# A change to a kernel

A Trainium2 kernel in raw Bass. Each change is traced through the code before it is run; then its result is given, and at the end why.

## The inputs

From the reference program:

~~~python
D_MODEL = 1024
BATCH = 1
SEQ = 512
DEPTH = 1
DEC_BATCH = 1
DEC_SEQ = 1024
PAST_LEN = 128
N_MEM = 256
GRID_W = 64
HEAD_DIM = 64
D_MIX = D_MODEL
D_SGU = D_MIX // 2
SGU_HEADS = D_SGU // HEAD_DIM
D_NA = D_MIX - D_SGU
NA_HEADS = D_NA // HEAD_DIM
D_IN = 2 * D_SGU + 3 * D_NA
CHUNK = 128
NA_KH_MAX = 8
NA_KW = 16
NA_QCOLS = 16
NA_KCOLS = 2 * NA_KW
N_COL_BLOCKS = GRID_W // NA_QCOLS
XA_HEADS = 4
XA_HEAD_DIM = 128
D_XA = XA_HEADS * XA_HEAD_DIM
N_GROUPS = 4
EXPERTS_PER_GROUP = 8
N_EXPERTS = N_GROUPS * EXPERTS_PER_GROUP
TOP_K_IN_GROUP = 2
D_EXPERT = 128
EPS = 1e-6
kernel_name = 'hymba_gmlp_natten_hmoe_encoder'
_drawn_inputs = setup_inputs
def setup_inputs(seed: int = 0) -> dict:
    key = jax.random.key(seed)
    ks = jax.random.split(key, 32)
    nrm = lambda k, shape, s: jax.random.normal(k, shape, jnp.float32) * s
    gain = lambda k, shape: 1.0 + 0.02 * jax.random.normal(k, shape, jnp.float32)
    L = DEPTH
    return {
        'x_prompt': nrm(ks[0], (BATCH, SEQ, D_MODEL), 1.0),
        'x_sample': nrm(ks[1], (DEC_BATCH, DEC_SEQ, D_MODEL), 1.0),
        'mem_prompt': nrm(ks[2], (BATCH, N_MEM, D_MODEL), 1.0),
        'mem_sample': nrm(ks[3], (DEC_BATCH, N_MEM, D_MODEL), 1.0),
        'g_mix': gain(ks[4], (L, D_MODEL)),
        'w_in': nrm(ks[5], (L, D_MODEL, D_IN), D_MODEL ** -0.5),
        'g_sgu_v': gain(ks[6], (L, D_SGU)),
        'sgu_w': nrm(ks[7], (L, SGU_HEADS, CHUNK, CHUNK), CHUNK ** -0.5),
        'sgu_b': 1.0 + nrm(ks[8], (L, SGU_HEADS, CHUNK), 0.02),
        'na_rpb': nrm(ks[9], (L, NA_HEADS, 2 * NA_KH_MAX - 1, 2 * NA_KW - 1), 0.1),
        'g_out_a': gain(ks[10], (L, D_SGU)),
        'g_out_b': gain(ks[11], (L, D_NA)),
        'w_out': nrm(ks[12], (L, D_MIX, D_MODEL), D_MIX ** -0.5),
        'g_xattn': gain(ks[13], (L, D_MODEL)),
        'g_mem': gain(ks[14], (L, D_MODEL)),
        'w_xq': nrm(ks[15], (L, D_MODEL, D_XA), D_MODEL ** -0.5),
        'w_xkv': nrm(ks[16], (L, D_MODEL, 2 * D_XA), D_MODEL ** -0.5),
        'w_xo': nrm(ks[17], (L, D_XA, D_MODEL), D_XA ** -0.5),
        'g_moe': gain(ks[18], (L, D_MODEL)),
        'w_router_group': nrm(ks[19], (L, D_MODEL, N_GROUPS), D_MODEL ** -0.5),
        'w_router_expert': nrm(ks[20], (L, D_MODEL, N_EXPERTS), D_MODEL ** -0.5),
        'w_exp_gate': nrm(ks[21], (L, N_EXPERTS, D_MODEL, D_EXPERT), D_MODEL ** -0.5),
        'w_exp_up': nrm(ks[22], (L, N_EXPERTS, D_MODEL, D_EXPERT), D_MODEL ** -0.5),
        'w_exp_down': nrm(ks[23], (L, N_EXPERTS, D_EXPERT, D_MODEL), D_EXPERT ** -0.5),
        'g_final': gain(ks[24], (D_MODEL,)),
    }
def setup_inputs(seed=0):
    import zlib
    import numpy as np
    out = dict(_drawn_inputs(seed))
    spreads = {}
    factors = {'g_sgu_v': 3.302,
     'sgu_b': 3.382,
     'g_out_a': 2.897,
     'g_out_b': 2.825,
     'g_xattn': 8.0,
     'g_mem': 5.429,
     'g_final': 8.114,
     'g_moe': 8.0}
    for name, (base, spread) in spreads.items():
        noise = np.random.default_rng([zlib.crc32(name.encode()), seed]).standard_normal(out[name].shape)
        drawn = base * np.exp(spread * noise) if base else spread * noise
        out[name] = __import__('jax').numpy.asarray(drawn.astype(out[name].dtype))
    for name, factor in factors.items():
        out[name] = (out[name] * factor).astype(out[name].dtype)
    return out
~~~

## The kernel

This version passes the check below. Parts that the changes do not touch are left out, as marked.

~~~python
import concourse.bass as bass
from concourse import mybir
from contextlib import ExitStack
F32 = mybir.dt.float32
F32R = mybir.dt.float32r
I32 = mybir.dt.int32
ALU = mybir.AluOpType
ACT = mybir.ActivationFunctionType
AX = mybir.AxisListType.X
P = 128
D = 1024
KT = D // P
SEQ_P, SEQ_S = 512, 1024
T = SEQ_P + SEQ_S
NT = T // P
CH = 512
NCH = T // CH
N_MEM = 256
HALF = 512
NH = 8
HD = 64
NPAIR = NH // 2
GW = 64
KC = 32
QC = 16
QROWS = 4
GTOK = QROWS * GW
NKG = T // GTOK
KREL = 12
XH = 4
NG, EPG = 4, 8
NE = NG * EPG
FE = 128
# ... lines 34 to 40 left out
NOVER = (2 * T + NE * (P - 1)) // P - NE
NOVER += 4 - NOVER % 4
NBLK = NE + NOVER
RING = 8
def hymba_encoder(nc, a, y_prompt, y_sample):
    ctx = ExitStack()
    with ctx:
# ... lines 48 to 52 left out
        def at(kb, *shape, dt=F32):
            used[0] += 1
            base = nc.sbuf_base + (-nc.sbuf_base) % 32
            return nc.alloc_sbuf_tensor_at(f"at_{kb}_{used[0]}".replace(".", "_"), [P, *shape], dt, offset=base + int(kb * 1024))[:]
        bank = [ctx.enter_context(nc.psum_tensor(f"bank{i}", [P, 512], F32)) for i in range(8)]
        def dram(name, shape, dt=F32):
            return nc.dram_tensor(name, shape, dt, kind="Internal").ap()
        y_mix = dram("y_mix", [T, 2 * HALF])
# ... lines 61 to 63 left out
        y_exp = dram("y_exp", [NBLK * P, D])
# ... lines 65 to 99 left out
        qk = at(144, NH, T)
        vals = at(0, NKG * 4, HALF)
        q_diag = [at(132 + 2 * j, 4, 2, QROWS, QC) for j in range(2)]
        na_o = [at(136 + j, 4, HD) for j in range(2)]
        na_p = [at(138 + 3 * j, 2, KREL * KC) for j in range(2)]
        na_pT = [at(194 + 3 * j, 2, KREL * KC) for j in range(2)]
        H = at(0, NT, D)
        w_out = [at(48 + 16 * n, KT, HALF) for n in range(2)]
        w_out_hi = [at(kb, KT, HALF, dt=F32R) for kb in (80, 128)]
        w_out_lo = [at(48 + 16 * n, KT, HALF, dt=F32R) for n in range(2)]
        y_cat = [at(96 + 4 * j, D) for j in range(2)]
        x_res = [at(104 + 4 * j, D) for j in range(2)]
# ... lines 112 to 121 stand in the diff
        w_xq = at(80, KT, HALF)
        w_xo = at(144, XH, D)
        w_xo_hi = at(176, XH, D, dt=F32R)
        w_xo_lo = at(144, XH, D, dt=F32R)
        h_T = at(48, KT, CH)
        q_x = [at(160, XH, CH), at(96 + 24, XH, CH)]
        p_x = [at(72 + 2 * n, 2, N_MEM) for n in range(4)]
        pT_x = at(96, XH, 2, CH)
        o_hi, o_lo = at(64, XH, CH, dt=F32R), at(112, XH, CH, dt=F32R)
        r_T = [at(168 + 4 * j, KT, P) for j in range(2)]
        w_rt = at(202, KT, NG + NE)
        logit = at(203.25, NT, NG + NE)
# ... lines 134 to 137 left out
        zeros = at(206.5, 256)
# ... lines 139 to 153 left out
        before = at(184.25, P)
# ... lines 155 to 178 left out
        vals_here = [sem(f"vals_here_{n}") for n in range(NKG // 2)]
        v_stored, ya_stored = pair("v_stored"), pair("ya_stored")
        na_stored = pair("na_stored")
        const_made, ident_made, fill_made, bias_neg = (sem(n) for n in ("const_made", "ident_made", "fill_made", "bias_neg"))
# ... lines 183 to 190 left out
        hi_made, lo_made = sem("hi_made"), sem("lo_made")
        diag_zero, diag_ready, s_done, s_biased, s_min, p_exp, s_rcp = (
            sem(n) for n in ("diag_zero", "diag_ready", "s_done", "s_biased", "s_min", "p_exp", "s_rcp"))
        pt_done, pt_evac_s, pt_evac_v, o_done, o_evac = (
            sem(n) for n in ("pt_done", "pt_evac_s", "pt_evac_v", "o_done", "o_evac"))
        w_out_here, w_xkv_here, w_xq_here, w_xo_here, w_rt_here = (sem(n) for n in ("w_out_here", "w_xkv_here", "w_xq_here", "w_xo_here", "w_rt_here"))
        y_here, xr_here = pair("y_here"), pair("xr_here")
        yb_ready, yt_done = pair("yb_ready"), pair("yt_done")
        yT_evac, wo_done, h_added = sem("yT_evac"), sem("wo_done"), pair("h_added")
        mem_here = pair("mem_here")
        n_sq, n_eps, n_rs, n_ready, nt_done, nt_evac = (sem(n) for n in ("n_sq", "n_eps", "n_rs", "n_ready", "nt_done", "nt_evac"))
# ... lines 202 to 205 left out
        route, route_exp, exp_done, chosen, route_const, count_done, slot_ready = (
            sem(n) for n in ("route", "route_exp", "exp_done", "chosen", "route_const", "count_done", "slot_ready"))
# ... lines 208 to 213 left out
        y_sent, all_sent, unused_filled = pair("y_sent"), sem("all_sent"), sem("unused_filled")
        f_add, f_out = sem("f_add"), sem("f_out")
        yg_here, out_sent = pair("yg_here"), pair("out_sent")
        TPC = CH // P
        norms = [("mem", n) for n in range(4)] + [("h", t) for t in range(NT)] + [("moe", t) for t in range(NT)]
        groups = []
        stages = []
        def mm(*group):
            stages.append(("mm", len(groups)))
            groups.append(group)
        def T_of(*norm):
            stages.append(("T", norms.index(norm)))
        def interleave(*lists):
            longest = max(len(calls) for calls in lists)
            for n in range(longest):
                for calls in lists:
                    for m in range(n * len(calls) // longest, (n + 1) * len(calls) // longest):
                        calls[m][0](*calls[m][1:])
        def routing_of(tiles):
            calls = [(T_of, "moe", tiles[0])]
            for t, nxt in zip(tiles, tiles[1:]):
                calls += [(mm, "route", t), (T_of, "moe", nxt)]
            return calls + [(mm, "route", tiles[-1])]
        def S(n):
            stages.append(("S", n))
        def PT(n):
            stages.append(("PT", n))
        for n in range(4):
            T_of("mem", n)
        interleave([(mm, "k_mem", h) for h in range(XH)] + [(mm, "v_mem", n) for n in range(4)],
                   [(T_of, "h", n) for n in range(TPC)])
# ... lines 245 to 286 stand in the diff
            sq_at[n] = place["T", n - 2] + 1
        for n in range(1, len(norms)):
            pre_at[n] = place["T", n - 1]
        for n, (kind, t) in enumerate(norms):
            if kind == "moe":
                after = place["mm", groups.index(("xo", t, 1))] + 1
# ... lines 293 to 296 left out
        for k, st in enumerate(stages):
            order += [("sq", n) for n in range(len(norms)) if sq_at[n] == k]
# ... lines 299 to 324 left out
        NSTEP = 2 * NKG
        def na_steps():
            return [(2 * g + n, g, (2 * n, 2 * n + 1)) for g in range(NKG) for n in range(2)]
        def is_first(i, j):
            return isinstance(i, int) and i == 0 and j == 0
        W_UVV_PLACE = {1: 0, 0: 2, 2: 3}
        def split_x(t):
            return 1 if isinstance(t, int) and t == 0 else 3 + t
        def split_xT(n):
            return 3 + NT + (0 if n == 0 else n + 1)
        def split_w_qk(i, j):
            if is_first(i, j):
                return split_xT(0) + 1
            return 3 + NT + NCH + 2 * i + j
        def split_w_out(n):
            return 3 + NT + NCH + NH + n
        def split_y(t):
            return 3 + NT + NCH + NH + 2 + t
        SPLIT_W_XO = split_y(NT)
        def split_o(c, h):
            return SPLIT_W_XO + 1 + XH * c + h
        def make_hi(act, place, hi, x):
            nc.scalar.activation(hi, x, ACT.Copy).then_inc(hi_made, 1)
        def make_lo(dve, place, lo, x, hi):
            dve.wait_ge(hi_made, place + 1)
            nc.vector.tensor_tensor(lo, x, hi.bitcast(F32), ALU.subtract).then_inc(lo_made, 1)
        def split_products(out, terms):
            for k, (w_hi, w_lo, x_hi, x_lo) in enumerate(terms):
# ... lines 353 to 356 left out
        def first_then_loop(eng, n, body):
            body(0)
            with eng.Fori(1, n) as i:
                body(i)
        def tiles(eng, body, pairs=NT // 2):
# ... lines 362 to 377 left out
        def _(sp):
# ... lines 379 to 382 left out
            sp.dma_start(w_uvv[1], w_in[:, :, HALF:2 * HALF]).then_inc(w_in_here[1], 16)
# ... lines 384 to 391 left out
            sp.dma_start(w_uvv[0], w_in[:, :, 0:HALF]).then_inc(w_in_here[0], 16)
            sp.dma_start(w_uvv[2], w_in[:, :, 4 * HALF:5 * HALF]).then_inc(w_in_here[2], 16)
            rpb = a["na_rpb"][0]
            sp.wait_ge(fill_made, 1)
            sp.dma_start(pad_t[0:NH * 15, 39:55], rpb.rearrange("h r c -> (h r) c")[:, 7:23]).then_inc(pad_here, 16)
            sp.wait_ge(pad_here, 16)
            sp.dma_start(rpb_pad, pad_t[0:NH * 15, :]).then_inc(pad_here, 16)
            sp.wait_ge(pad_here, 32)
            sp.wait_ge(fill_made, 2)
            pad = rpb_pad.rearrange("(h r) c -> h r c", r=15)
            spread = 0
            for qc in range(QC):
                dst = bias_src[qc:P:QC]
# ... lines 405 to 415 left out
            def channel_tiles(i):
                for j in range(2):
                    sp.wait_ge(qk_done[j], i)
                    sp.dma_start(w_qk[j], w_in[:, :, bass.ds(2 * HALF + (2 * i + j) * P, P)]).then_inc(w_qk_here[j], 16)
            def spread_bias(h):
                for qr in range(QROWS):
                    p0 = (h % 2) * HD + qr * QC
                    src = bias_src[h * QC:(h + 1) * QC]
                    sp.dma_start(na_bias[p0:p0 + QC, h // 2], src[:, :, 3 - qr:15 - qr]).then_inc(bias_here, 16)
                    sp.dma_start(na_bias_row[p0:p0 + QC, h // 2, :, qr:qr + 8], src[:, :, 3:11]).then_inc(bias_here, 16)
            sp.wait_ge(att_done, NT)
            channel_tiles(0)
            sp.wait_ge(bias_neg, 2)
            for h in range(NH // 2):
                spread_bias(h)
            channel_tiles(1)
            for h in range(NH // 2, NH):
# ... lines 433 to 442 stand in the diff
            for g in range(NKG):
                rows = v_att[g * GTOK:(g + 1) * GTOK].rearrange("(r c) n -> r c n", c=GW)
                for n in range(4):
                    sp.dma_start(vals[:, 4 * g + n], rows[:, COL_START[n]:COL_START[n] + KC]).then_inc(vals_here[g // 2], 16)
# ... lines 447 to 477 stand in the diff
                for j in range(2):
# ... lines 479 to 487 stand in the diff
                one = slice(e, e + 1) if isinstance(e, int) else bass.ds(e, 1)
                sp.dma_start(w_gu[n][:, 0], a["w_exp_gate"][0, one].rearrange("e (k p) f -> p (e k) f", p=P)).then_inc(w_e_here[n], 16)
                sp.dma_start(w_gu[n][:, 1], a["w_exp_up"][0, one].rearrange("e (k p) f -> p (e k) f", p=P)).then_inc(w_e_here[n], 16)
# ... lines 491 to 496 stand in the diff
                sp.wait_ge(n_ready, n + 1)
                sp.dma_start(xn_moe[t * P:(t + 1) * P], hs[n % 2]).then_inc(xn_stored[n % 2], 16)
                if t == TPC - 1:
                    sp.wait_ge(mm_done, n_groups["q", NCH - 1, XH - 1] + 1)
# ... lines 501 to 505 left out
            with sp.Fori(0, NE // RING - 1) as r:
# ... lines 507 to 514 left out
            for t in range(NT):
# ... lines 516 to 519 left out
                for n in range(2):
                    sp.dma_start(y[2 * (t % 2) + n], out_st[t % 2][n * HD:(n + 1) * HD]).then_inc(out_sent[t % 2], 16)
# ... lines 522 to 525 left out
        def _(pool):
# ... lines 527 to 541 left out
            def load_x(rows, i, j):
                pool.wait_ge(xt_done[j], i)
                pool.dma_start(x_in[j], rows).then_inc(x_here[j], 16)
# ... lines 545 to 576 left out
            def head_pair(hp):
                for g in range(NKG):
                    pool.wait_ge(s_done, 2 * (NSTEP * hp + max(2 * g - 2, 0)))
                    for half in range(2):
                        rows = slice(half * HD, (half + 1) * HD)
                        q = qk[rows, hp, g * GTOK:(g + 1) * GTOK].rearrange("p (r n c) -> p n r c", n=4, c=QC)
                        pool.tensor_copy(q_diag[g % 2][rows, :, half], q).then_inc(diag_ready, 1)
# ... lines 584 to 632 left out
        def _(act):
# ... lines 634 to 659 left out
            def tile_work(i, j, last):
# ... lines 661 to 680 left out
                act.dma_start(v_att[bass.ds(t * P, P)], v_st[j]).then_inc(v_stored[j], 16)
# ... lines 682 to 689 left out
                for r in range(2):
                    dst = y_mix[bass.ds(i * GTOK, GTOK), 0:HALF].rearrange("(n r c) d -> n r c d", n=4, r=QROWS)
                    act.dma_start(dst[:, 2 * j + r], y_an[j][r * GW:(r + 1) * GW]).then_inc(ya_stored[j], 16)
# ... lines 693 to 697 left out
            for j in range(2):
                act.wait_ge(ya_stored[j], 16 * 2 * NT // 2)
# ... lines 700 to 710 left out
            def head_pair(hp):
                base = NSTEP * hp
                def exps(s):
                    width = len(NA_GROUPS[s // 2][0]) * P
                    act.wait_ge(s_min, base + s + 1)
                    for n in range(2):
                        p = na_p[s % 2][:, n, 0:width]
                        nc.scalar.activation(p, p, ACT.Exp, bias=na_st[:, 2 * (s % 2) + n:2 * (s % 2) + n + 1], scale=-1.0,
                                             accum_out=na_st[:, 4 + 2 * (s % 2) + n:5 + 2 * (s % 2) + n]).then_inc(p_exp, 1)
                def evac_pT(s):
                    width = len(NA_GROUPS[s // 2][0]) * P
                    act.wait_ge(pt_done, base + s + 1)
                    act.wait_ge(o_done, base + s - 1 if s >= 1 else base)
                    nc.scalar.activation(na_pT[s % 2][:, 0, 0:width], bank[4][:, 0:width], ACT.Copy).then_inc(pt_evac_s, 1)
                for s in range(NSTEP + 1):
                    if s < NSTEP:
# ... lines 727 to 737 stand in the diff
                nc.scalar.activation(yb_junk, y_cat[j][:, HALF:], ACT.Square, scale=HALF ** -0.5,
                                     accum_out=ms[:, j:j + 1]).then_inc(x_sq[j], 1)
            def split_y_tile(i, j):
                t = 2 * i + j
                act.wait_ge(yT_evac, 2 * (t + 1))
# ... lines 743 to 748 stand in the diff
            def out_tile(i, j, last, last_pair):
                if not last_pair:
                    square_y(i + 1, j)
                if not last:
                    split_y_tile(*((i, 1) if j == 0 else (i + 1, 0)))
# ... lines 754 to 764 stand in the diff
                    eng.wait_ge(mm_evac, n_groups["xo", t, 1] + 1)
            act.wait_ge(x_sq[1], NT)
            for what, n in order:
                if what == "sq":
                    wait_source(act, n)
                    if n >= 2:
                        act.wait_ge(nt_done, n - 1)
                    stored = (n - n_norms["moe", 0]) // 2
                    if stored > 0:
                        act.wait_ge(xn_stored[n % 2], 16 * stored)
                    nc.scalar.activation(hs[n % 2], source(n), ACT.Square, scale=D ** -0.5,
# ... lines 776 to 792 left out
                elif what == "PT":
                    c, t, hp = n // 8, (n % 8) // 2, n % 2
                    act.wait_ge(ptx_done, n + 1)
                    if n % 8 == 0 and c > 0:
                        act.wait_ge(mm_done, n_groups["o", c - 1, XH - 1] + 1)
# ... lines 798 to 803 left out
            def expert(b, half, n, r):
# ... lines 805 to 807 left out
                act.wait_ge(y_sent[n % 2], 16 * half)
                nc.scalar.activation(y_st[n % 2][:, 0:HALF], bank[5][:], ACT.Copy).then_inc(y_evac_s, 1)
                act.wait_ge(y_evac_s, b + 1)
                act.wait_ge(y_evac_v, b + 1)
                act.dma_start(y_exp[bass.ds(b * P, P)], y_st[n % 2]).then_inc(y_sent[n % 2], 16)
            expert_blocks(act, expert)
            act.wait_ge(table_ready, 1)
            act.wait_ge(unused_filled, 16 * NOVER)
            overflow_blocks(act, expert)
            used = act.value_load(over_n[0:1, 0:1], min_val=0, max_val=NOVER)
            act.wait_ge(y_sent[0], 16 * (NE // 2) + 16 * ((used + 1) // 2))
            act.wait_ge(y_sent[1], 16 * (NE // 2) + 16 * (used // 2))
# ... lines 820 to 828 left out
        def _(dve):
            nc.vector.memset(pad_t, MASKED).then_inc(fill_made, 1)
            nc.vector.memset(bias_src, MASKED).then_inc(fill_made, 1)
            nc.vector.memset(zeros, 0.0).then_inc(fill_made, 1)
# ... lines 833 to 861 left out
            def tile_work(i, j, last):
# ... lines 863 to 876 left out
                nc.vector.tensor_tensor(mixed.rearrange("p (h d) -> p h d", h=NH), bank[5][:].rearrange("p (h d) -> p h d", h=NH),
                                        sgu_b.unsqueeze(2).to_broadcast([P, NH, HD]), ALU.add).then_inc(mix_bias, 1)
# ... lines 879 to 883 left out
                dve.wait_ge(ya_stored[j], 32 * i)
# ... lines 885 to 889 left out
            for j in range(2):
                dve.wait_ge(ya_stored[j], 16 * 2 * NT // 2)
# ... lines 892 to 903 left out
            dve.wait_ge(bias_here, 16 * 3 * QC + 16 * 2 * NH * QROWS)
            def head_pair(hp):
                base = NSTEP * hp
                def scores(s):
                    keys, first, row_masked = NA_GROUPS[s // 2]
                    width = len(keys) * P
                    kind = s % 2
                    bias = (na_bias_row if row_masked else na_bias)[:, hp, kind:kind + 2, first:first + width // KC]
                    for n in range(2):
                        dve.wait_ge(s_done, 2 * (base + s) + n + 1)
                        if n == 0:
                            dve.wait_ge(pt_done, base + s - 1 if s >= 1 else base)
                        nc.vector.scalar_tensor_tensor(
                            na_p[s % 2][:, n, 0:width].rearrange("p (r c) -> p r c", c=KC),
                            bank[2 * (s % 2) + n][:, 0:width].rearrange("p (r c) -> p r c", c=KC), -NA_SCALE,
                            bias[:, n], ALU.mult, ALU.add).then_inc(s_biased, 1)
                    dve.wait_ge(s_biased, 2 * (base + s + 1))
                    nc.vector.tensor_reduce(na_st[:, 2 * (s % 2):2 * (s % 2) + 2], na_p[s % 2][:, :, 0:width], AX, ALU.min).then_inc(s_min, 1)
                def evac_pT(s):
                    width = len(NA_GROUPS[s // 2][0]) * P
                    dve.wait_ge(p_exp, 2 * (base + s + 1))
                    dve.wait_ge(o_evac, 2 * (base + s - 1) if s >= 1 else 2 * base)
                    nc.vector.reciprocal(na_st[:, 8 + 2 * (s % 2):10 + 2 * (s % 2)], na_st[:, 4 + 2 * (s % 2):6 + 2 * (s % 2)]).then_inc(s_rcp, 1)
                    dve.wait_ge(pt_done, base + s + 1)
                    dve.wait_ge(o_done, base + s - 1 if s >= 1 else base)
                    nc.vector.tensor_copy(na_pT[s % 2][:, 1, 0:width], bank[5][:, 0:width]).then_inc(pt_evac_v, 1)
                def evac_o(s):
                    g = s // 2
                    dve.wait_ge(o_done, base + s + 1)
                    dve.wait_ge(s_rcp, base + s + 1)
                    if s % 2 == 0:
                        dve.wait_ge(na_stored[g % 2], 32 * (3 * hp + g // 2))
                    for half in range(2):
                        rows = slice(half * HD, (half + 1) * HD)
                        o = bank[6 + s % 2][rows, 0:2 * P].rearrange("p (n d) -> p n d", n=2)[:, :, half * HD:(half + 1) * HD]
                        r = na_st[rows, 8 + 2 * (s % 2):10 + 2 * (s % 2)].unsqueeze(2).to_broadcast([HD, 2, HD])
                        nc.vector.tensor_tensor(na_o[g % 2][rows, 2 * (s % 2):2 * (s % 2) + 2], o, r, ALU.mult).then_inc(o_evac, 1)
                for s in range(NSTEP + 2):
                    if s < NSTEP:
                        scores(s)
                    if 1 <= s <= NSTEP:
# ... lines 945 to 954 stand in the diff
            def gain_evac(dst, n, gain, done):
                g = gain[:, 4 * n:4 * n + 4].unsqueeze(2).to_broadcast([P, 4, P])
                nc.vector.tensor_tensor(dst, bank[n][:].rearrange("p (k t) -> p k t", k=4), g, ALU.mult).then_inc(done, 1)
            def evac_yT(i, j):
                dve.wait_ge(yt_done[j], i + 1)
                if not is_first(i, j):
                    dve.wait_ge(wo_done, 2 * i + j - 1)
                for n in range(2):
                    gain_evac(y_T[j][:, 4 * n:4 * n + 4], n, g_out, yT_evac)
            def split_y_tile(i, j):
# ... lines 965 to 970 stand in the diff
            def add_rows(i, j, last, last_pair):
                if not last:
                    nxt = (i, 1) if j == 0 else (i + 1, 0)
                    evac_yT(*nxt)
                    split_y_tile(*nxt)
                if not last_pair:
                    scale_y(i + 1, j)
                t = 2 * i + j
                dve.wait_ge(wo_done, t + 1)
                dve.wait_ge(xr_here[j], 32 * (i + 1))
                for n in range(2):
                    cols = slice(n * HALF, (n + 1) * HALF)
                    nc.vector.tensor_tensor(H[:, t, cols], bank[2 + 2 * j + n][:], x_res[j][:, cols], ALU.add).then_inc(h_added[j], 1)
            out_tiles(dve, add_rows)
# ... lines 985 to 991 stand in the diff
                    dve.wait_ge(nt_done, n + 1)
                    if kind == "mem":
                        dst, gain = mem_T[:, :, t * P:(t + 1) * P], g_mem
                    elif kind == "h":
                        if t % TPC == 0 and t > 0:
                            dve.wait_ge(mm_done, n_groups["q", t // TPC - 1, XH - 1] + 1)
                        dst, gain = h_T[:, :, (t % TPC) * P:(t % TPC + 1) * P], g_xattn
                    else:
                        if t >= 2:
                            dve.wait_ge(mm_done, n_groups["route", t - 2] + 1)
                        dst, gain = r_T[t % 2], g_moe
                    for b in range(2):
                        gain_evac(dst[:, 4 * b:4 * b + 4], b, gain, nt_evac)
                elif what == "mm":
# ... lines 1006 to 1008 left out
                    if kind == "xo":
                        t, half = which
                        cols = slice(half * HALF, (half + 1) * HALF)
                        nc.vector.tensor_tensor(H[:, t, cols], H[:, t, cols], b[:], ALU.add).then_inc(mm_evac, 1)
# ... lines 1013 to 1016 left out
                    elif kind == "route":
                        nc.vector.tensor_copy(logit[:, which[0]], b[:, 0:NG + NE]).then_inc(mm_evac, 1)
                    else:
                        dst = {"k_mem": lambda: k_mem[:, which[0]], "v_mem": lambda: v_mem[:, which[0]],
                               "q": lambda: q_x[which[0] % 2][:, which[1]]}[kind]()
                        nc.vector.tensor_copy(dst, b[:]).then_inc(mm_evac, 1)
# ... lines 1023 to 1040 left out
            def step(ins):
                done[0] += 1
                ins.then_inc(route, 1)
                dve.wait_ge(route, done[0])
# ... lines 1045 to 1155 left out
        def _(pe):
# ... lines 1157 to 1178 left out
            def tile_work(i, j, last):
# ... lines 1180 to 1192 left out
                if first:
                    pe.wait_ge(lo_made, W_UVV_PLACE[2] + 1)
# ... lines 1195 to 1200 left out
                for h in range(NH):
                    mm = nc.tensor.matmul(bank[5][:, h * HD:(h + 1) * HD], sgu_wT[:, h], v_n[:, h * HD:(h + 1) * HD],
                                          start=True, stop=True)
                mm.then_inc(mix_done, 1)
# ... lines 1205 to 1207 left out
            def channel_tiles(i):
                for j in range(2):
                    pe.wait_ge(lo_made, split_w_qk(i, j) + 1)
                    pe.wait_ge(qk_evac_v[j], 2 * i)
                    pe.wait_ge(qk_evac_s[j], i)
                    for n in range(NCH):
                        c = slice(n * CH, (n + 1) * CH)
                        if is_first(i, j):
                            pe.wait_ge(lo_made, split_xT(n) + 1)
# ... lines 1217 to 1220 left out
            for j in range(2):
                pe.wait_ge(qk_evac_v[j], NH)
                pe.wait_ge(qk_evac_s[j], NH // 2)
            def head_pair(hp):
                base = NSTEP * hp
                def scores(s):
                    g = s // 2
                    keys = NA_GROUPS[g][0]
                    if s % 2 == 0:
                        pe.wait_ge(diag_ready, 2 * (NKG * hp + g + 1))
                    pe.wait_ge(s_biased, 2 * (base + s) - 2 if s >= 1 else 2 * base)
                    for n in range(2):
                        block = 2 * (s % 2) + n
                        q = q_diag[g % 2][:, block].rearrange("p h r c -> p (h r c)")
                        row0 = keys[0] * QROWS
                        k = qk[:, NPAIR + hp].rearrange("p (r c) -> p r c", c=GW)
                        k = k[:, row0:row0 + QROWS * len(keys), COL_START[block]:COL_START[block] + KC]
                        nc.tensor.matmul(bank[2 * (s % 2) + n][:, 0:P * len(keys)], q, k, start=True, stop=True).then_inc(s_done, 1)
                def transpose_p(s):
                    nk = len(NA_GROUPS[s // 2][0])
                    pe.wait_ge(p_exp, 2 * (base + s + 1))
                    pe.wait_ge(pt_evac_s, base + s)
                    pe.wait_ge(pt_evac_v, base + s)
                    for n in range(2):
                        for k in range(nk):
                            last = nc.tensor.transpose(bank[4 + n][:, k * P:(k + 1) * P], na_p[s % 2][:, n, k * P:(k + 1) * P], ident)
                    last.then_inc(pt_done, 1)
                def values(s):
                    keys = NA_GROUPS[s // 2][0]
                    pe.wait_ge(pt_evac_s, base + s + 1)
                    pe.wait_ge(pt_evac_v, base + s + 1)
                    pe.wait_ge(vals_here[keys[-1] // 2], 16 * 4 * 2)
                    pe.wait_ge(vals_here[keys[0] // 2], 16 * 4 * 2)
                    pe.wait_ge(o_evac, 2 * (base + s - 1) if s >= 1 else 2 * base)
                    for n in range(2):
                        for k, kg in enumerate(keys):
                            last = nc.tensor.matmul(bank[6 + s % 2][:, n * P:(n + 1) * P], na_pT[s % 2][:, n, k * P:(k + 1) * P],
                                                    vals[:, 4 * kg + 2 * (s % 2) + n, bass.ds(hp * P, P)],
                                                    start=(k == 0), stop=(k == len(keys) - 1))
                    last.then_inc(o_done, 1)
                for s in range(NSTEP + 2):
                    if s < NSTEP:
                        scores(s)
                    if 1 <= s <= NSTEP:
                        transpose_p(s - 1)
# ... lines 1266 to 1273 stand in the diff
                for k in range(KT):
                    last = nc.tensor.transpose(bank[k // 4][:, (k % 4) * P:(k % 4 + 1) * P], y_cat[j][:, k * P:(k + 1) * P], ident)
                last.then_inc(yt_done[j], 1)
            transpose_y(0, 0)
            def out_tile(i, j, last):
                if j == 0:
                    transpose_y(i, 1)
                elif not last:
                    transpose_y(i + 1, 0)
                t = 2 * i + j
                pe.wait_ge(lo_made, split_y(t) + 1)
                pe.wait_ge(h_added[j], 2 * i)
                for n in range(2):
                    mm = split_products(bank[2 + 2 * j + n][:], [(y_hi[j][:, k], y_lo[j][:, k], w_out_hi[n][:, k], w_out_lo[n][:, k])
                                                                 for k in range(KT)])
                mm.then_inc(wo_done, 1)
            tiles(pe, out_tile)
            for j in range(2):
                pe.wait_ge(h_added[j], NT)
            for what, n in stages:
                if what == "T":
                    pe.wait_ge(n_ready, n + 1)
                    pe.wait_ge(nt_evac, 2 * n)
                    for k in range(KT):
                        last = nc.tensor.transpose(bank[k // 4][:, (k % 4) * P:(k % 4 + 1) * P], hs[n % 2][:, k * P:(k + 1) * P], ident)
                    last.then_inc(nt_done, 1)
                elif what == "mm":
# ... lines 1301 to 1312 left out
                    elif kind == "q":
                        c, h = which
                        pe.wait_ge(w_xq_here, 16)
                        pe.wait_ge(nt_evac, 2 * (n_norms["h", TPC * c + TPC - 1] + 1))
# ... lines 1317 to 1322 left out
                    elif kind == "xo":
                        t, half = which
                        pe.wait_ge(lo_made, SPLIT_W_XO + 1)
                        pe.wait_ge(mm_evac, n_groups["o", t // TPC, XH - 1] + 1)
                        rows, cols = slice(t % TPC * P, (t % TPC + 1) * P), slice(half * HALF, (half + 1) * HALF)
                        split_products(b[:], [(o_hi[:, h, rows], o_lo[:, h, rows], w_xo_hi[:, h, cols], w_xo_lo[:, h, cols])
                                              for h in range(XH)]).then_inc(mm_done, 1)
                        continue
                    else:
                        t = which[0]
                        pe.wait_ge(w_rt_here, 32)
                        pe.wait_ge(nt_evac, 2 * (n_norms["moe", t] + 1))
                        b = b[:, 0:NG + NE]
                        steps = [(r_T[t % 2][:, k], w_rt[:, k]) for k in range(KT)]
                    for k, (w, x) in enumerate(steps):
                        mm = nc.tensor.matmul(b if kind == "route" else b[:], w, x, start=(k == 0), stop=(k == len(steps) - 1))
                    mm.then_inc(mm_done, 1)
                elif what == "S":
                    c, t, hp = n // 8, (n % 8) // 2, n % 2
                    seq = 0 if c * CH < SEQ_P else 1
                    pe.wait_ge(mm_evac, n_groups["q", c, XH - 1] + 1)
                    if n >= 2:
                        pe.wait_ge(px_exp, 2 * (n - 1))
                    for h in (2 * hp, 2 * hp + 1):
                        mm = nc.tensor.matmul(bank[6 + n % 2][:, (h % 2) * N_MEM:(h % 2 + 1) * N_MEM],
                                              q_x[c % 2][:, h, t * P:(t + 1) * P], k_mem[:, h, seq * N_MEM:(seq + 1) * N_MEM],
                                              start=True, stop=True)
                    mm.then_inc(sx_done, 1)
# ... lines 1351 to 1378 left out
            def expert(b, half, n, r):
                pe.wait_ge(xgt_evac, 2 * (b + 1))
                pe.wait_ge(w_e_here[n], 48 * (r + 1))
                for k in range(KT):
                    mm = nc.tensor.matmul(bank[2][:, 0:2 * FE], x_gT[n % 2][:, k], w_gu[n][:, :, k], start=(k == 0), stop=(k == KT - 1))
# ... lines 1384 to 1390 left out
                for k in range(2):
                    mm = nc.tensor.matmul(bank[5 + k][:], act_T[n % 2], w_dn[n][:, k * HALF:(k + 1) * HALF], start=True, stop=True)
# ... lines 1393 to 1414 left out
~~~

## The check

Each version is built for the chip and then run in the instruction-level simulator with its race detector on. The run must end, and the outputs must be finite and agree with the reference within bounds. A version can fail by a data race, a semaphore race, a deadlock, NaN or inf, wrong values, a read of memory that it has not written, or a refusal by the build. The simulator fills memory that was never written with NaN and refuses most reads of bytes that still belong to an earlier tile. The race detector takes semaphore waits and drains, with what follows from them, as order. Queue order serves between TensorE's matmuls and transposes, except in the row-tile case below; on another engine it does not order a compute instruction's write after an earlier compute instruction's read, whatever the distance. It also counts as data races, when nothing orders them, two engines on one PSUM bank and 32-partition quadrant, reads included; two matmuls from different row tiles of one tiling mode into one bank and quadrant; and two Pool instructions in which different Q7 cores both read or both write the same 16 partitions, the cores being counted from each operand's start partition. A wait on an engine's compute instruction covers its earlier compute instructions. Most reads of SBUF or PSUM bytes last written under another tensor's name are refused, padding included.

## Change 1, to the kernel above

~~~diff
--- before.py
+++ after.py
@@ -112,10 +112,10 @@
         y_T = [at(112 + 4 * j, KT, P) for j in range(2)]
         y_hi = [at(176 + 4 * j, KT, P, dt=F32R) for j in range(2)]
         y_lo = [at(112 + 4 * j, KT, P, dt=F32R) for j in range(2)]
-        yb_junk = at(198, HALF)
-        mem_in = [at(120 + 4 * j, D) for j in range(2)]
+        yb_junk = at(200, HALF)
+        mem_in = [at(kb, D) for kb in (120, 124, 184, 188)]
         w_xkv = at(144, KT, D)
-        mem_T = at(176, KT, 4 * P)
+        mem_T = at(64, KT, 4 * P)
         k_mem = at(128, XH, 4 * P)
         v_mem = at(136, 4, HALF)
         hs = [at(194 + 4 * j, D) for j in range(2)]
@@ -245,42 +245,31 @@
         for h in range(XH):
             mm("q", 0, h)
         interleave([(S, n) for n in range(4)], [(T_of, "h", TPC + n) for n in range(TPC)])
+        def xo_of(c):
+            return [(mm, "xo", TPC * c + t, half) for t in range(TPC) for half in range(2)]
         for c in range(NCH):
-            if c > 0:
-                for n in range(4):
-                    S(8 * c + n)
-            softmax = []
+            softmax = [] if c == 0 else [(S, 8 * c + n) for n in range(4)]
             for n in range(8):
                 softmax.append((PT, 8 * c + n))
                 if n < 4:
                     softmax.append((S, 8 * c + 4 + n))
-            if c + 1 < NCH:
-                interleave(softmax, [(mm, "q", c + 1, h) for h in range(XH)])
+            if c == 0:
+                interleave(softmax, [(mm, "q", 1, h) for h in range(XH)])
+            elif c + 1 < NCH:
+                interleave(softmax, xo_of(c - 1), [(T_of, "h", TPC * (c + 1) + n) for n in range(TPC)]
+                           + [(mm, "q", c + 1, h) for h in range(XH)])
             else:
-                interleave(softmax, routing_of(range(TPC, 2 * TPC)))
+                interleave(softmax, xo_of(c - 1), routing_of(range(TPC)))
             for h in range(XH):
                 mm("o", c, h)
-            xo = [(mm, "xo", TPC * c + t, half) for t in range(TPC) for half in range(2)]
-            if c == 0:
-                interleave(xo, [(T_of, "h", 2 * TPC + n) for n in range(TPC)])
-            elif c + 1 < NCH:
-                interleave(xo, routing_of(range(TPC)))
-            else:
-                for call in xo[:3]:
-                    call[0](*call[1:])
-                last = 2 * TPC
-                T_of("moe", last)
-                for n, call in enumerate(xo[3:]):
-                    call[0](*call[1:])
-                    if n == 1:
-                        mm("route", last)
-                        T_of("moe", last + 1)
-                    elif n == 3:
-                        mm("route", last + 1)
-                        T_of("moe", last + 2)
-                mm("route", last + 2)
-                T_of("moe", last + 3)
-                mm("route", last + 3)
+        xo, last = xo_of(NCH - 1), 2 * TPC
+        interleave(xo, routing_of(range(TPC, 2 * TPC)) + [(T_of, "moe", last), (mm, "route", last)])
+        T_of("moe", last + 1)
+        mm("route", last + 1)
+        T_of("moe", last + 2)
+        mm("route", last + 2)
+        T_of("moe", last + 3)
+        mm("route", last + 3)
         place = {st: n for n, st in enumerate(stages)}
         sq_at, pre_at = {0: 0, 1: 0}, {0: 0}
         for n in range(2, len(norms)):
@@ -433,10 +422,6 @@
                 spread_bias(h)
             with sp.Fori(2, NH // 2) as i:
                 channel_tiles(i)
-            sp.wait_ge(fill_made, 3)
-            for b in range(NE, NBLK):
-                sp.dma_start(y_exp[b * P:(b + 1) * P].rearrange("p (a c) -> p a c", c=256),
-                             zeros.unsqueeze(1).to_broadcast([P, D // 256, 256])).then_inc(unused_filled, 16)
             for j in range(2):
                 sp.wait_ge(v_stored[j], 16 * NT // 2)
                 sp.wait_ge(qk_done[j], NH // 2)
@@ -447,31 +432,44 @@
             for n in range(2):
                 cols = a["w_out"][0][:, n * HALF:(n + 1) * HALF]
                 sp.dma_start(w_out[n], cols.rearrange("(k p) n -> p k n", p=P)).then_inc(w_out_here, 16)
+            def store_group(hp, g):
+                sp.wait_ge(o_evac, 4 * (NKG * hp + g + 1))
+                for half in range(2):
+                    dst = y_mix[g * GTOK:(g + 1) * GTOK, bass.ds(HALF + (2 * hp + half) * HD, HD)]
+                    sp.dma_start(dst.rearrange("(n q) d -> q n d", n=4),
+                                 na_o[g % 2][half * HD:(half + 1) * HD]).then_inc(na_stored[g % 2], 16)
             def head_pair(hp):
                 for g in range(NKG):
-                    sp.wait_ge(o_evac, 4 * (NKG * hp + g + 1))
-                    for half in range(2):
-                        dst = y_mix[g * GTOK:(g + 1) * GTOK, bass.ds(HALF + (2 * hp + half) * HD, HD)]
-                        sp.dma_start(dst.rearrange("(n q) d -> q n d", n=4),
-                                     na_o[g % 2][half * HD:(half + 1) * HD]).then_inc(na_stored[g % 2], 16)
-            first_then_loop(sp, NPAIR, head_pair)
-            for j in range(2):
-                sp.wait_ge(na_stored[j], 16 * 2 * NPAIR * NKG // 2)
-                sp.wait_ge(ya_stored[j], 16 * 2 * NT // 2)
+                    store_group(hp, g)
+            head_pair(0)
+            with sp.Fori(1, NPAIR - 1) as hp:
+                head_pair(hp)
+            for g in range(NKG - 1):
+                store_group(NPAIR - 1, g)
             def load_rows(i, j, x_rows):
-                sp.wait_ge(yt_done[j], i)
+                if not (isinstance(i, int) and i == 0):
+                    sp.wait_ge(yt_done[j], i)
                 sp.dma_start(y_cat[j], y_mix[bass.ds((2 * i + j) * P, P)]).then_inc(y_here[j], 16)
-                sp.wait_ge(h_added[j], 2 * i)
+                if not (isinstance(i, int) and i == 0):
+                    sp.wait_ge(h_added[j], 2 * i)
                 x_rows = x_rows.rearrange("(r n c) d -> n r c d", n=4, c=QC)
                 for n in range(2):
                     sp.dma_start(x_res[j][n * HD:(n + 1) * HD], x_rows[2 * j + n]).then_inc(xr_here[j], 16)
             for j in range(2):
+                sp.wait_ge(ya_stored[j], 16 * 2 * NT // 2)
+            sp.wait_ge(na_stored[0], 32 * (3 * (NPAIR - 1) + 1))
+            sp.wait_ge(s_biased, 2 * NPAIR * NSTEP)
+            for j in range(2):
                 load_rows(0, j, a["x_prompt"][0][0:GTOK])
+            store_group(NPAIR - 1, NKG - 1)
+            for j in range(2):
+                sp.wait_ge(na_stored[j], 16 * 2 * NPAIR * NKG // 2)
             sp.dma_start(w_xkv, a["w_xkv"][0].rearrange("(k p) n -> p k n", p=P)).then_inc(w_xkv_here, 16)
             sp.dma_start(w_rt[:, :, 0:NG], a["w_router_group"][0].rearrange("(k p) n -> p k n", p=P)).then_inc(w_rt_here, 16)
             sp.dma_start(w_rt[:, :, NG:], a["w_router_expert"][0].rearrange("(k p) n -> p k n", p=P)).then_inc(w_rt_here, 16)
-            for j in range(2):
-                sp.dma_start(mem_in[j], a["mem_prompt"][0][j * P:(j + 1) * P]).then_inc(mem_here[j], 16)
+            for n, rows in enumerate((a["mem_prompt"][0], a["mem_sample"][0])):
+                for j in range(2):
+                    sp.dma_start(mem_in[2 * n + j], rows[j * P:(j + 1) * P]).then_inc(mem_here[j], 16)
             for j in range(2):
                 load_rows(1, j, a["x_prompt"][0][GTOK:2 * GTOK])
             with sp.Fori(2, NT // 2) as i:
@@ -479,9 +477,6 @@
                     load_rows(i, j, a["x_sample"][0][bass.ds(i * GTOK - SEQ_P, GTOK)])
             sp.wait_ge(wo_done, NT)
             sp.dma_start(w_xq, a["w_xq"][0].rearrange("(k p) n -> p k n", p=P)).then_inc(w_xq_here, 16)
-            for j in range(2):
-                sp.wait_ge(n_ready, j + 1)
-                sp.dma_start(mem_in[j], a["mem_sample"][0][j * P:(j + 1) * P]).then_inc(mem_here[j], 16)
             def load_expert(e, n, used):
                 if used is not None:
                     sp.wait_ge(y_done, used)
@@ -491,6 +486,10 @@
                 sp.dma_start(w_dn[n], a["w_exp_down"][0, one].rearrange("e p d -> (e p) d")).then_inc(w_e_here[n], 16)
             sp.wait_ge(mm_done, 2 * XH)
             sp.dma_start(w_xo, a["w_xo"][0].rearrange("(k p) n -> p k n", p=P)).then_inc(w_xo_here, 16)
+            sp.wait_ge(fill_made, 3)
+            for b in range(NE, NBLK):
+                sp.dma_start(y_exp[b * P:(b + 1) * P].rearrange("p (a c) -> p a c", c=256),
+                             zeros.unsqueeze(1).to_broadcast([P, D // 256, 256])).then_inc(unused_filled, 16)
             first_moe = n_norms["moe", 0]
             for n in range(first_moe, len(norms)):
                 t = norms[n][1]
@@ -727,11 +726,7 @@
                         exps(s)
                     if s >= 1:
                         evac_pT(s - 1)
-            head_pair(0)
-            act.wait_ge(w_out_here, 32)
-            make_hi(act, split_w_out(0), w_out_hi[0], w_out[0])
-            with act.Fori(1, NPAIR) as hp:
-                head_pair(hp)
+            first_then_loop(act, NPAIR, head_pair)
             def square_y(i, j):
                 act.wait_ge(y_here[j], 16 * (i + 1))
                 act.wait_ge(x_sq[1 - j], NT // 2 + i + j)
@@ -743,6 +738,8 @@
                 make_hi(act, split_y(t), y_hi[j], y_T[j])
             for j in range(2):
                 square_y(0, j)
+            act.wait_ge(w_out_here, 32)
+            make_hi(act, split_w_out(0), w_out_hi[0], w_out[0])
             act.wait_ge(pt_done, NPAIR * NSTEP)
             make_hi(act, split_w_out(1), w_out_hi[1], w_out[1])
             split_y_tile(0, 0)
@@ -754,11 +751,11 @@
             out_tiles(act, out_tile)
             def source(n):
                 kind, t = norms[n]
-                return mem_in[n % 2] if kind == "mem" else H[:, t]
+                return mem_in[n] if kind == "mem" else H[:, t]
             def wait_source(eng, n):
                 kind, t = norms[n]
                 if kind == "mem":
-                    eng.wait_ge(mem_here[n % 2], 16 * (n // 2 + 1))
+                    eng.wait_ge(mem_here[n % 2], 32)
                 elif kind == "h":
                     eng.wait_ge(h_added[t % 2], 2 * (t // 2 + 1))
                 else:
@@ -945,10 +942,7 @@
                         evac_pT(s - 1)
                     if s >= 2:
                         evac_o(s - 2)
-            head_pair(0)
-            make_lo(dve, split_w_out(0), w_out_lo[0], w_out[0], w_out_hi[0])
-            with dve.Fori(1, NPAIR) as hp:
-                head_pair(hp)
+            first_then_loop(dve, NPAIR, head_pair)
             def scale_y(i, j):
                 dve.wait_ge(x_rs[j], NT // 2 + i + 1)
                 nc.vector.tensor_scalar(y_cat[j][:, HALF:], y_cat[j][:, HALF:], rs[:, j:j + 1], None, ALU.mult).then_inc(yb_ready[j], 1)
@@ -965,6 +959,7 @@
                 make_lo(dve, split_y(2 * i + j), y_lo[j], y_T[j], y_hi[j])
             for j in range(2):
                 scale_y(0, j)
+            make_lo(dve, split_w_out(0), w_out_lo[0], w_out[0], w_out_hi[0])
             evac_yT(0, 0)
             make_lo(dve, split_w_out(1), w_out_lo[1], w_out[1], w_out_hi[1])
             split_y_tile(0, 0)
@@ -985,7 +980,7 @@
             for what, n in order:
                 if what == "pre":
                     dve.wait_ge(n_rs, n + 1)
-                    src = mem_in[n % 2] if norms[n][0] == "mem" else H[:, norms[n][1]]
+                    src = mem_in[n] if norms[n][0] == "mem" else H[:, norms[n][1]]
                     nc.vector.tensor_scalar(hs[n % 2], src, rs[:, 4 + n % 2:5 + n % 2], None, ALU.mult).then_inc(n_ready, 1)
                 elif what == "T":
                     kind, t = norms[n]
@@ -1266,8 +1261,7 @@
                     if s >= 2:
                         values(s - 2)
             first_then_loop(pe, NPAIR, head_pair)
-            for j in range(2):
-                pe.wait_ge(na_stored[j], 16 * 2 * NPAIR * NKG // 2)
+            pe.wait_ge(o_evac, 2 * NPAIR * NSTEP)
             def transpose_y(i, j):
                 pe.wait_ge(yb_ready[j], i + 1)
                 pe.wait_ge(yT_evac, 2 * (2 * i + j))
~~~

### Trace

1. Hunks, in order.
 - Layout: `yb_junk` 198 to 200 KiB; `mem_in` two buffers to four (120, 124, 184, 188); `mem_T` 176 to 64.
 - Stage list: `xo` of chunk c-1 moves into chunk c's softmax; routing tiles move one chunk later.
 - SP: the fill of unused `y_exp` blocks moves from before attention to after the `w_xo` load.
 - SP: `store_group` is split out, the last group's store comes after `load_rows(0, j)`, and the full `na_stored` wait moves behind it. All four `mem_in` are loaded at once.
 - SP: the second `mem_in` load with its `n_ready` waits goes.
 - ACT and DVE: the split of `w_out[0]` moves from after head pair 0 to after `square_y`/`scale_y`.
 - ACT and DVE: memory norms read `mem_in[n]`, and ACT waits for `mem_here` at 32.
 - PE: the final wait on `na_stored` becomes `o_evac >= 2 * NPAIR * NSTEP`.

2. Layout, in KiB. `mem_T` is 8*512*4 = 16, so 64..80. It replaces `w_out_lo[1]` (64..80). DVE writes it after `nt_done`, which follows the PE's `wo_done` products in the same PE queue, so those reads are over. It later meets `o_hi` (64..72) and `p_x` (72..80), which come after the PE's `k_mem` and `v_mem` groups. `mem_in[2]` and `mem_in[3]` at 184..192 lie in `qk` (144..192), but are loaded after the full `na_stored` wait, hence after every score. `w_xo_hi` (176..192) needs `w_xo`, sent after `mm_done >= 2 * XH`, past all four memory norms. `yb_junk` at 200..202 leaves `na_pT[1]` (197..200). Its other neighbours are in left-out lines. `act.wait_ge(x_sq[1], NT)` separates it from `hs[1]`.

3. Stages. For c=1 the list is S, PT, xo of chunk 0, h norms 8..11, q of chunk 2. For c=2 it is softmax, xo of chunk 1, routing of 0..3. The moe norm of tile 0 needs `("xo", 0, 1)`, issued in c=1, so it is available. SP's wait at `t == TPC - 1` is for q of chunk 2, which is earlier than routing tile 3. No cycle appears in the printed lines. The reuse waits of `o_hi` are left out.

4. SP stores. Groups per head pair are 6. `head_pair(0)`, then hp 1 and 2 in the loop, then groups 0..4 of hp 3. Is `na_stored[0] >= 32 * (3 * 3 + 1)` = 320 ambiguous, since groups 2 and 4 share the semaphore? DVE writes group 2 only after `dve.wait_ge(na_stored[g % 2], 32 * (3 * hp + g // 2))` = 320, and SP stores group 2 only after its `o_evac`. So group 0's 32 is what meets 320. This closes on that DVE wait.

5. `load_rows(0, j)` reads `y_mix` rows 0..255, which are group 0 alone. Its right half is covered by 320 and its left half by the two `ya_stored` waits. The late store touches rows 1280..1535. In SBUF it writes `y_cat` (96..104) and `x_res` (104..112). The attention buffers seen from 132 upward leave the bias tables as the likely earlier users there. Those are read by DVE `scores`, and `s_biased >= 2 * 4 * 12` = 96 is the last such read. The tables' own addresses are left out, so this closes only as far as the printed lines go.

6. What else relied on `y_here` following the full `na_stored` wait? Before the change, SP waited for 16*2*4*6/2 = 384 on both `na_stored` semaphores before loading `y_cat`. ACT's `square_y(0, j)` waits `y_here[j]`, so everything after it on ACT was behind every store from `na_o`. After the change `y_here` carries `na_stored[0] >= 320`, `s_biased >= 96`, `ya_stored`, and the order of SP's earlier instructions. Those include the issue of store 4.

7. ACT then runs, in order: `square_y(0, 0)`, `square_y(0, 1)`, `act.wait_ge(w_out_here, 32)`, `make_hi` of `w_out[0]`, `act.wait_ge(pt_done, NPAIR * NSTEP)`, and `make_hi(act, split_w_out(1), w_out_hi[1], w_out[1])`. `w_out_hi[1]` is at 128 with KT*HALF*4 = 16 KiB, so 128..144. That range holds `q_diag` (132..136), `na_o` (136..138) and `na_p` (138..144). `pt_done >= 48` covers `na_p`, read by the last transposes, and `q_diag`, since the scores precede those transposes on the PE.

8. Does anything cover `na_o`? The last trips for hp 3: after `transpose_p(11)` raises `pt_done` to 48, the PE still has `values(11)`, after which DVE does `evac_o(11)`. That writes `na_o[1]` (137..138), two writes of [64, 2, 64], taking `o_evac` to 96. SP then waits 4*(18+6) = 96 and stores group 5 from `na_o[1]`. ACT waits on neither `o_done` 48, nor `o_evac` 96, nor `na_stored[1]` 384. Its `evac_pT(11)` waits `o_done` of base + 10 = 46, which covers `values` up to s = 9. `x_sq[1] >= NT // 2` in `square_y(0, 0)` comes from ACT's own earlier work. `make_hi` has no wait inside.

9. So ACT's write of 128..144 is unordered with DVE's write of `na_o[1]` at s=11 and with the DMA that reads `na_o[1]`. For group 4, `na_o[0]` (136..137) is read by a DMA that is issued but not awaited: 320 stops two stores short of 384. The Trainium skill's DMA page says that only the full completion increment shows a DMA finished. Could DVE's progress supply the order for group 5? Its last writes come after `o_done` 48, and ACT never waits for that. The order is missing on every schedule.

10. Other places. PE's `o_evac >= 96` matches two increments per step over 48 steps and frees banks 0 and 1 for `transpose_y`; it gives ACT nothing at this point, since `make_hi` of `w_out[1]` precedes `split_y_tile(0, 0)`, the first ACT wait on `yT_evac`. On DVE, `make_lo` of `w_out[0]` is placed after `scale_y` and has its `hi_made` wait. `mem_here[j]` receives two loads of 16, so the wait for 32 is exact. The moved `y_exp` fill still waits `fill_made` 3 and keeps the `unused_filled` count.

11. The counts and the stage order hold. The fault is the lost order between the last `na_o` accesses and ACT's write of `w_out_hi[1]`. If ACT ran ahead, values would also be damaged, but the race detector needs only the missing order. The forecast is a data race in SBUF at 136..138 KiB.

Verdict before the run: it fails with a data race (chance of passing: 4 in 100).

### Result

The version failed with a data race.

~~~text
RaceCondition: Single-core race (core 0)
WRITE(at_128_60_108) without proper synchronization with prior op READ(at_137_51_99) that updates na_stored_1 to 368, but this WRITE only waited on na_stored_1 >= 352. The prior op is SDMA packets on HWDGE queue of SP (qSPDynamicHW) engines 0,1,2,3,4,5,6,7,8,9,10,11,12,13,14,15 (#212 on engine 0).
Prior Instruction I-608 :  SP DMACopy wait:S[o_evac]>=96 out=[dt.float32@y_mix_set+1311616:[[1024, 64], [65536, 4], [1, 64]]] in=[dt.float32@at_137_51_99_set:[[256, 64], [64, 4], [1, 64]]] queue=qSPDynamicHW mode=Copy oob_is_err=True cce_op=AluOpType.bypass single_packet=False ant_dge_precooked=False  update:S[na_stored_1]+=16
Current Instruction I-2431 : ACT Activation wait:S[pt_done]>=48 out=[dt.float32r@at_128_60_108_set:[[4096, 128], [1, 4096]]] in=[dt.float32@at_64_58_106_set:[[4096, 128], [1, 4096]], 0, 1, 0] func=ActivationFunctionType.Copy  update:S[hi_made]++1
~~~

## Trying a fix

Steps 8 and 9 found it: `at_128_60_108` is `w_out_hi[1]`, `at_137_51_99` is `na_o[1]`, and 352 is DVE's group 5 wait, below this store's 368. ACT needs both `na_stored` at 384 before `make_hi` of `w_out[1]`; waiting there keeps the early `load_rows`.

~~~diff
--- before.py
+++ after.py
@@ -742,4 +742,6 @@
             make_hi(act, split_w_out(0), w_out_hi[0], w_out[0])
             act.wait_ge(pt_done, NPAIR * NSTEP)
+            for j in range(2):
+                act.wait_ge(na_stored[j], 16 * 2 * NPAIR * NKG // 2)
             make_hi(act, split_w_out(1), w_out_hi[1], w_out[1])
             split_y_tile(0, 0)
~~~

Each semaphore ends at 16 * 2 * 4 * 3 = 384, so the wait covers every DMA that reads `na_o` and the DVE writes before them. SP's last store needs only `o_evac` 96, which ACT has served by then, so no cycle forms. What remains at risk are neighbours placed in left-out lines: `yb_junk` at 200 KiB, the bias tables under `y_cat`, and the reordered norm stages. The printed lifetimes agree, which favours a pass. Chance of passing: 85 in 100.

The patched version passed the check.

The pass bears out the missing store order. The wait for `na_stored[1]` at 384 cures the fault; the patched version was not run on a chip. "ACT needs both `na_stored` at 384" asks too much. SP issues group 4's stores before the `y_cat` load, both spread over the same 16 rings, and within one ring a later packet's write comes after an earlier packet's read. So `y_here` already puts group 4's reads of `na_o[0]` before ACT's write, and the wait on `na_stored[0]` is redundant there. ACT's second `w_out` split and the `split_y_tile(0, 0)` behind it now come after the last stores. "352 is DVE's group 5 wait" fits as a number, but no printed chain carries that wait to ACT. "needs only `o_evac` 96" omits the waits that SP passes before it, such as `s_biased` 96.

## Why change 1 failed

The rule that decides is the detector's: a write over a buffer must be ordered after a DMA's read of it. A wait for that DMA's completion gives this order, and so does one for a later DMA whose writes follow that read on every ring that the read uses; the reader's issue on SP alone is not enough. Group 5's stores are issued after both first `y_cat` loads, so `y_here` gives their reads no order. In the passing kernel SP loaded `y_cat` after the full store waits, and ACT inherited them through `y_here`.

A chip can be harmed: the Trainium skill's DMA page says only the full increment shows completion, so the DMA could store weights into `y_mix`. That damage is not run.

The trace in hindsight. Steps 6 to 9 decided it, and they hold for group 5. Step 9 is wrong to count group 4's store as a missing order: 320 does stop short of its increments, but its reads come before the writes of the `y_cat` load on the same rings, and ACT waits for that load. Recounted: 32*10 = 320, 32*12 = 384, 4*(18+6) = 96, base 36 + 10 = 46. The failing run settles group 5's DMA read against ACT's write. It does not name the pair of steps 8 and 9 with DVE's write, which was not run alone. The patched version covers that pair by the wait for `na_stored[1]` at 384, since SP issues group 5's stores after `o_evac` 96. Steps 2, 3 and 5 rested partly on left-out lines: neighbours of `yb_junk`, reuse waits of `o_hi`, and the bias tables' addresses. The patched version passed with those parts unchanged.

To carry over. When a load is hoisted above a full wait on outstanding stores, list every engine that inherited that wait through the load's semaphore, and check that each later write over the stored buffers is still ordered after the stores' reads, by a wait or by what follows from one.
